# A change to a kernel

A Trainium2 kernel in raw Bass. Each change is traced through the code before it is run; then its result is given, and at the end why.

## The inputs

From the reference program:

~~~python
D_MODEL = 1024
BATCH = 1
SEQ = 256
DEPTH = 1
CHUNK = 64
MIX_WIDTH = D_MODEL
ATT_WIDTH = D_MODEL // 2
HD = 64
N_Q = ATT_WIDTH // HD
N_KV = 2
GROUP = N_Q // N_KV
ML_WIDTH = MIX_WIDTH - ATT_WIDTH
ML_H = 4
ML_D = ML_WIDTH // ML_H
CONV_W = 4
ROPE_THETA = 10000.0
ATT_Q_W = N_Q * HD
ATT_KV_W = N_KV * HD
IN_SIZES = (ATT_Q_W, ATT_KV_W, ATT_KV_W, ML_WIDTH, ML_WIDTH, ML_WIDTH, ML_WIDTH, ML_H, ML_H)
IN_WIDTH = ATT_Q_W + 2 * ATT_KV_W + 4 * ML_WIDTH + 2 * ML_H
N_MEM = 256
MEM_HEADS = 4
MEM_HD = D_MODEL // MEM_HEADS
N_EXPERTS = 32
TOP_K = 4
D_FF = D_MODEL
SWIGLU_LIMIT = 7.0
SWIGLU_ALPHA = 1.702
MOE_BLOCK = 256
DEEPNORM_ALPHA = (2.0 * DEPTH) ** 0.25
DEEPNORM_BETA = (8.0 * DEPTH) ** -0.25
LN_EPS = 1e-5
kernel_name = 'hybrid_swa_mlstm_moe_encoder_layer'
_drawn_inputs = setup_inputs
def setup_inputs(seed: int = 0) -> dict:
    key = jax.random.key(seed)
    ks = iter(jax.random.split(key, 32))
    nrm = lambda shape: jax.random.normal(next(ks), shape, jnp.float32)
    L = DEPTH
    beta = DEEPNORM_BETA
    col_scale = np.concatenate([
        np.ones(ATT_Q_W + ATT_KV_W), np.full(ATT_KV_W, beta),
        np.ones(2 * ML_WIDTH), np.full(ML_WIDTH, beta), np.ones(ML_WIDTH + 2 * ML_H)]).astype(np.float32)
    return {
        'x': nrm((BATCH, SEQ, D_MODEL)),
        'mem': nrm((BATCH, N_MEM, D_MODEL)),
        'w_in': nrm((L, D_MODEL, IN_WIDTH)) * (D_MODEL ** -0.5) * jnp.asarray(col_scale),
        'conv_w': nrm((L, CONV_W, 2 * ML_WIDTH)) * (CONV_W ** -0.5),
        'conv_b': 0.02 * nrm((L, 2 * ML_WIDTH)),
        'attn_sinks': 0.5 * nrm((L, N_Q)),
        'b_igate': 0.1 * nrm((L, ML_H)),
        'b_fgate': jnp.linspace(3.0, 6.0, ML_H)[None, :] + 0.1 * nrm((L, ML_H)),
        'mlstm_norm_w': 1.0 + 0.02 * nrm((L, ML_WIDTH)),
        'w_out': nrm((L, MIX_WIDTH, D_MODEL)) * (MIX_WIDTH ** -0.5) * beta,
        'ln1_g': 1.0 + 0.02 * nrm((L, D_MODEL)),
        'ln1_b': 0.02 * nrm((L, D_MODEL)),
        'w_cq': nrm((L, D_MODEL, D_MODEL)) * (D_MODEL ** -0.5),
        'w_ck': nrm((L, D_MODEL, D_MODEL)) * (D_MODEL ** -0.5),
        'w_cv': nrm((L, D_MODEL, D_MODEL)) * (D_MODEL ** -0.5) * beta,
        'w_co': nrm((L, D_MODEL, D_MODEL)) * (D_MODEL ** -0.5) * beta,
        'ln2_g': 1.0 + 0.02 * nrm((L, D_MODEL)),
        'ln2_b': 0.02 * nrm((L, D_MODEL)),
        'w_router': nrm((L, D_MODEL, N_EXPERTS)) * (D_MODEL ** -0.5),
        'b_router': 0.01 * nrm((L, N_EXPERTS)),
        'w_gu': nrm((L, N_EXPERTS, D_MODEL, 2 * D_FF)) * (D_MODEL ** -0.5) * beta,
        'b_gu': 0.02 * nrm((L, N_EXPERTS, 2 * D_FF)),
        'w_down': nrm((L, N_EXPERTS, D_FF, D_MODEL)) * (D_FF ** -0.5) * beta,
        'b_down': 0.02 * nrm((L, N_EXPERTS, D_MODEL)),
        'ln3_g': 1.0 + 0.02 * nrm((L, D_MODEL)),
        'ln3_b': 0.02 * nrm((L, D_MODEL)),
    }
def setup_inputs(seed=0):
    import zlib
    import numpy as np
    out = dict(_drawn_inputs(seed))
    spreads = {}
    factors = {'conv_b': 8.0,
     'attn_sinks': 56.068,
     'b_igate': 64.0,
     'mlstm_norm_w': 23.522,
     'b_router': 7.414,
     'b_gu': 8.0,
     'b_down': 6.277,
     'ln3_g': 8.03,
     'ln3_b': 7.986}
    for name, (base, spread) in spreads.items():
        noise = np.random.default_rng([zlib.crc32(name.encode()), seed]).standard_normal(out[name].shape)
        drawn = base * np.exp(spread * noise) if base else spread * noise
        out[name] = __import__('jax').numpy.asarray(drawn.astype(out[name].dtype))
    for name, factor in factors.items():
        out[name] = (out[name] * factor).astype(out[name].dtype)
    return out
~~~

## The kernel

This version passes the check below. Parts that the changes do not touch are left out, as marked.

~~~python
from contextlib import ExitStack
import concourse.bass as bass
from concourse import mybir
F32 = mybir.dt.float32
BF16 = mybir.dt.bfloat16
I32 = mybir.dt.int32
U32 = mybir.dt.uint32
ALU = mybir.AluOpType
ACT = mybir.ActivationFunctionType
AX_X = mybir.AxisListType.X
P = 128
D = 1024
SEQ = 256
TT = SEQ // P
# ... lines 15 to 27 left out
N_EXP = 32
TOP_K = 4
# ... lines 30 to 41 left out
SLOTS = 32
GROUPS = P // SLOTS
Q = D // GROUPS
MAX_PASSES = N_EXP + (SEQ * TOP_K) // (SLOTS + 1) + 2
EXP_CHUNKS = 6
UNROLL = 2
LOOPS = N_EXP // UNROLL
SLOT = 4096
RING = 12
FRONT_SLOTS = 6
PIECES = ["akav", "mq", "mk", "mo", "mv", "aq", "ck0", "ck1", "cv1", "wo0", "wo1", "cv0", "cq0", "cq1", "co0", "co1"]
# ... lines 53 to 55 left out
HEAVY_AT = RANK_AT.index(UNROLL)
UNITS_PER_EXPERT = EXP_CHUNKS // 2
# ... lines 58 to 68 left out
def layer_program(nc, x, memT, x_kv, w_mq, w_in, conv_p, early, early_par, late, w_out, ln_p, ln2_cols, w_cq, w_ck, w_cv, w_co,
                  w_router, b_router, w_gu, b_gu, w_down, b_down, out):
    with ExitStack() as ctx:
# ... lines 72 to 83 left out
        wk = sb("wk", [P, 3424])
        psum = [ctx.enter_context(nc.psum_tensor(f"bank{i}", [P, 512], F32)) for i in range(8)]
        def slot_words(i):
            return ring[:, i * SLOT:(i + 1) * SLOT]
        half = SLOT // 2
        S6, S7, S8, S9, S10, S11 = (slot_words(i) for i in range(6, 12))
        memV = S8[:, 0:half].rearrange("p (t n) -> p t n", t=2)
        ebuf = S8[:, half:SLOT]
        memK = S9[:, 0:half].rearrange("p (k t) -> p k t", k=KT)
        memT_sb = S9[:, half:SLOT].rearrange("p (k t) -> p k t", k=KT)
        qbuf = S10[:, 0:half]
        early_c = S10[:, half:half + E_W]
        head = ring[:, RING * SLOT - KT * HEAD_W:].rearrange("p (k n) -> p k n", k=KT)
        xk, kv_w = head[:, :, 0:SEQ], head[:, :, SEQ:HEAD_W]
        tT = S11[:, 0:half].rearrange("p (k t) -> p k t", k=KT)
# ... lines 99 to 104 stand in the diff
        cqT = qbuf.rearrange("p (m t) -> p m t", m=8)
        decay = ebuf[:, 0:1536].rearrange("p (b h t) -> p b h t", b=3, h=ML_H)
        av = ebuf[:, 1536:2048].rearrange("p (c d) -> p c d", c=4)
        cPT = ebuf.rearrange("p (m h t) -> p m h t", m=2, h=MEM_H)
        cP = S10[:, half:SLOT].rearrange("p (h t m) -> p h t m", h=MEM_H, t=TT)
        sigq = S6[:, 0:2048].rearrange("p (m t) -> p m t", m=8)
        prob = S6[:, 0:2048].rearrange("p (t h k) -> p t h k", t=TT, h=N_Q)
        probT = S6[:, 2048:4096].rearrange("p (t h q) -> p t h q", t=TT, h=N_Q)
        row_parts = S6[0:ROWS, 2048:2560].bitcast(BF16).rearrange("p (t h s) -> p t h s", t=TT, h=ML_H)
        value_parts = S6[:, 2560:2572].bitcast(BF16)
        rest = S6[:, 2576:2592].rearrange("p (i c) -> p i c", i=2)
        ident_b, ones_b = S6[:, 2592:2656].bitcast(BF16), S6[:, 2656:2720].bitcast(BF16)
# ... lines 117 to 134 left out
        bdown3 = route_c[:, 0:4 * P].bitcast(BF16)
# ... lines 136 to 179 left out
        xg = wk[:, 0:256].rearrange("p (b g s) -> p b g s", b=2, g=GROUPS)
        xg_second = sm[:, 0:256].rearrange("p (b g s) -> p b g s", b=2, g=GROUPS)
        xrows = wk[:, 256:256 + Q]
# ... lines 183 to 190 left out
        actT = wk[:, 1920:1920 + 2 * P].rearrange("p (b g s) -> p b g s", b=2, g=GROUPS)
# ... lines 192 to 198 left out
        ysb = wk[:, 2176:2688]
        onehot = wk[:, 2176:2432].rearrange("p (j e) -> p j e", j=8)
        tmp8 = wk[:, 2432:2688].rearrange("p (j e) -> p j e", j=8)
        scatT = wk[:, 2688:2944]
        no_rows = wk[:, 2688:2944].bitcast(BF16)
        own_count, keys, beaten, placed, pos_row, earlier, npass_row, npass_own = (wk[:, 512 + 32 * i:544 + 32 * i] for i in range(8))
# ... lines 205 to 213 left out
        first, last = wk[:, 2960:2961], wk[:, 2961:2962]
# ... lines 215 to 246 left out
        lst = sm[:, 220:244].rearrange("p (t c s) -> p t c s", t=TT, c=2)
# ... lines 248 to 256 left out
        unit_landed = [sem(f"unit_landed{i}") for i in range(UNROLL * UNITS_PER_EXPERT)]
        slot_landed = {i: sem(f"slot_landed{i}") for i in (*range(FRONT_SLOTS), *range(FRONT_SLOTS, RING, 2))}
# ... lines 259 to 291 left out
        osel_ready, bias_used = sem("osel_ready"), sem("bias_used")
        centred, scaled_rows, lnm_ready = sem("centred"), sem("scaled_rows"), sem("lnm_ready")
        high_ready, high_taken = sem("high_ready"), sem("high_taken")
        bdown_split, bdown_moved = sem("bdown_split"), sem("bdown_moved")
        chunk_used = [sem(f"chunk_used{c}") for c in range(EXP_CHUNKS)]
        hot_ready, hotg_ready, gath_done, xg_ready = sem("hot_ready"), sem("hotg_ready"), sem("gath_done"), sem("xg_ready")
        gcl_ready, sgm_ready, act_ready = sem("gcl_ready"), sem("sgm_ready"), sem("act_ready")
        scT_done, scT_ready, aT_done, aT_ready = sem("scT_done"), sem("scT_ready"), sem("aT_done"), sem("aT_ready")
        y_ready, scattered = sem("y_ready"), sem("scattered")
        xrows_ready, xgT_done = sem("xrows_ready"), sem("xgT_done")
# ... lines 302 to 304 left out
        half_landed, quarter_landed = sem("half_landed"), sem("quarter_landed")
        y_low = sem("y_low")
        weighted, spread_ready, scale_ready, shifted = sem("weighted"), sem("spread_ready"), sem("scale_ready"), sem("shifted")
# ... lines 308 to 316 left out
        def chunk_slot(u, c):
            return UNIT_SLOT[u * UNITS_PER_EXPERT + c // 2] + c % 2
        front_loads = [len(range(s, len(PIECES), FRONT_SLOTS)) - (s == 0) if s < FRONT_SLOTS else 0 for s in range(RING)]
# ... lines 320 to 350 left out
        def _(sp):
# ... lines 352 to 354 left out
            def load_piece(n, piece):
# ... lines 356 to 359 left out
                sp.dma_start(slot_view(s, width), columns(w, c0, width)).then_inc(slot_landed[s], 16)
            for piece in LOAD_ORDER:
                if piece == "mq":
                    mq_words = slot_words(front_slot("mq")[0])
                    sp.dma_start(mq_words[:, 0:half], w_mq[:, 0:half]).then_inc(mq_half, 16)
                    sp.dma_start(mq_words[:, half:SLOT], w_mq[:, half:SLOT]).then_inc(slot_landed[front_slot("mq")[0]], 16)
# ... lines 366 to 370 left out
            def load_piece_of_expert(e, c):
                src = w_gu[e, c // 2] if c < 4 else w_down[e]
                landed = unit_landed[e * UNITS_PER_EXPERT + c // 2] if c % 2 else slot_landed[chunk_slot(e, c)]
                sp.dma_start(slot_words(chunk_slot(e, c)), src[:, (c % 2) * SLOT:(c % 2) * SLOT + SLOT]).then_inc(landed, 16)
            def load_unit(e, u, i):
                at = UNIT_SLOT[u * UNITS_PER_EXPERT + i] * SLOT
                src = w_gu[bass.ds(e, 1), i].rearrange("o p n -> (o p) n") if i < 2 else w_down[bass.ds(e, 1)].rearrange("o p n -> (o p) n")
                sp.dma_start(ring[:, at:at + 2 * SLOT], src).then_inc(unit_landed[u * UNITS_PER_EXPERT + i], 16)
# ... lines 379 to 399 left out
            def load_last_pieces(e, i, used):
                at = UNIT_SLOT[UNITS_PER_EXPERT + i]
                src = w_gu[bass.ds(e, 1), i].rearrange("o p n -> (o p) n") if i < 2 else w_down[bass.ds(e, 1)].rearrange("o p n -> (o p) n")
                sp.wait_ge(chunk_used[2 * i], used)
                sp.nop(nofuse=True)
                sp.dma_start(slot_words(at), src[:, 0:SLOT]).then_inc(slot_landed[at], 16)
                sp.wait_ge(chunk_used[2 * i + 1], used)
                sp.nop(nofuse=True)
                done = unit_landed[UNITS_PER_EXPERT + i]
                if i < 2:
                    sp.dma_start(slot_words(at + 1), src[:, SLOT:2 * SLOT]).then_inc(done, 16)
                else:
                    cuts = (0, half, half + half // 2, SLOT)
                    for lo, hi, landed in zip(cuts, cuts[1:], (half_landed, quarter_landed, done)):
                        sp.dma_start(slot_words(at + 1)[:, lo:hi], src[:, SLOT + lo:SLOT + hi]).then_inc(landed, 16)
            def load_later(e0, ending=False):
                passes_till = [sp.value_load(cum_i[0:1, bass.ds(e0 + (u - UNROLL), 1)], min_val=1, max_val=MAX_PASSES) for u in range(UNROLL)]
                experts = [sp.value_load(eid_i[0:1, bass.ds(e0 + u, 1)], min_val=0, max_val=N_EXP - 1) for u in range(UNROLL)]
                for u in range(UNROLL):
                    for i in range(UNITS_PER_EXPERT):
# ... lines 420 to 422 left out
                        sp.wait_ge(chunk_used[2 * i], passes_till[u])
                        sp.wait_ge(chunk_used[2 * i + 1], passes_till[u])
                        sp.nop(nofuse=True)
                        load_unit(experts[u], u, i)
            def load_in_pieces(e, u, i, used):
                at = UNIT_SLOT[u * UNITS_PER_EXPERT + i]
                src = w_gu[bass.ds(e, 1), i].rearrange("o p n -> (o p) n") if i < 2 else w_down[bass.ds(e, 1)].rearrange("o p n -> (o p) n")
                for h in range(2):
                    sp.wait_ge(chunk_used[2 * i + h], used)
                    sp.nop(nofuse=True)
                    landed = unit_landed[u * UNITS_PER_EXPERT + i] if h else slot_landed[at]
                    sp.dma_start(slot_words(at + h), src[:, h * SLOT:h * SLOT + SLOT]).then_inc(landed, 16)
# ... lines 435 to 448 left out
            sp.wait_ge(chunk_used[0], sp.value_load(cum_i[0:1, N_EXP - UNROLL:N_EXP - UNROLL + 1], min_val=1, max_val=MAX_PASSES))
            sp.dma_start(ln3p, ln_p[2:3].to_broadcast([P, 2 * D])).then_inc(ln_landed[2], 16)
# ... lines 451 to 455 left out
            sp.dma_start(out[P:2 * P, 512:D], res[:, 1, 512:D]).then_inc(stored, 16)
            sp.wait_ge(final_ready, 2)
            sp.dma_start(out[0:P, 512:D], normal_rows[:, 512:D]).then_inc(stored, 16)
            sp.wait_ge(stored, 32 * TT)
        @block.gpsimd
        def _(pool):
            steps_done = [0]
            def link(ins):
                steps_done[0] += 1
                ins.then_inc(pool_step, 1)
                pool.wait_ge(pool_step, steps_done[0])
# ... lines 467 to 477 left out
            low = slice(2 * N_EXP, P)
            link(nc.gpsimd.tensor_copy(bgu3[low, :], bgu_rest[low, :]))
            link(nc.gpsimd.tensor_tensor(bgu_raw[low, :], bgu_rest[low, :], bgu3[low, :], ALU.subtract))
            nc.gpsimd.tensor_copy(bgu3[low, :], bgu_raw[low, :]).then_inc(bgu_split, 1)
# ... lines 482 to 491 left out
            nc.gpsimd.memset(scatT, 0.0).then_inc(scT_ready, 1)
# ... lines 493 to 498 left out
            for i in range(2):
                s, n = front_slot(f"cv{i}")
                pool.wait_ge(slot_landed[s], 16 * n)
# ... lines 502 to 522 left out
            nc.gpsimd.tensor_tensor(low_cols, low_cols, lnp[:, D:D + 512], ALU.add).then_inc(x2_ready, 1)
            pool.wait_ge(tables_ready, 1)
            nc.gpsimd.tensor_copy(bdown3, bdown_parts).then_inc(bdown_moved, 1)
        @block.tensor
        def _(pe):
            mm = nc.tensor.matmul
# ... lines 529 to 535 left out
            def landed(piece):
                s, n = front_slot(piece)
                pe.wait_ge(slot_landed[s], 16 * n)
                return slot_view(s, SOURCE[piece][2])
            def project_T(u, rhs, between=None):
# ... lines 541 to 547 left out
                for m in range(4):
                    if between and m == 3:
                        between()
                    if u == "mq" and m == 2:
                        pe.wait_ge(slot_landed[front_slot(u)[0]], 16)
# ... lines 553 to 564 left out
            for k in range(KT):
# ... lines 566 to 568 left out
                for t in range(TT):
                    ins = mm(b1[:, VG * t:VG * t + VG], xk[:, k, t * P:(t + 1) * P], w[:, k, P:KV_W], start=k == 0 and t == 0, stop=k == KT - 1,
                             skip_group_check=True)
# ... lines 572 to 578 left out
            mm(psum[4][:, 20:24], tri, logf[:, 1, :], start=False, stop=True).then_inc(cum_ready, 1)
            def turn_parts(n):
                pe.wait_ge(parts_ready, n)
                mm(psum[7][0:ROWS, 0:P], value_parts, ident_b, start=True, stop=True).then_inc(turned, 1)
# ... lines 583 to 788 left out
            def add_rows(t, d):
                mm(psum[2 * t + d][:], scaled_ident, res[:, t, d * 512:(d + 1) * 512], start=False, stop=False, skip_group_check=True)
# ... lines 791 to 824 left out
            mm(psum[5][:], rstd_diag, res[:, 1, 512:D], start=False, stop=True).then_inc(high_ready, 1)
# ... lines 826 to 829 left out
            mm(psum[4][:, 32:64], strict, selm[:, 1, :], start=False, stop=True).then_inc(rank_ready, 1)
# ... lines 831 to 833 left out
            pe.wait_ge(scT_ready, 1)
            open_sum(0, 0)
            def strip(bank, g):
                return psum[bank][SLOTS * g:SLOTS * g + SLOTS, :]
            def gather(first=False):
                for t in range(TT):
                    if first and t == 1:
                        pe.wait_ge(x2_ready, 1)
                        pe.wait_ge(high_taken, 1)
                    for g in range(GROUPS):
                        ins = mm(strip(6, g)[:, 0:Q], hot[:, t, :], res[:, t, Q * g:Q * g + Q],
                                 start=t == 0, stop=t == 1, skip_group_check=True)
                ins.then_inc(gath_done, 1)
            def transpose_gathered():
# ... lines 848 to 863 stand in the diff
            sel = osel.to_broadcast([P, SLOTS])
            def half_columns(cols, g):
                return cols.rearrange("p (h n) -> p h n", h=2)[:, :, Q * g:Q * g + Q]
            def hidden(bank, g):
                return strip(bank, g).rearrange("p (h n) -> p h n", h=2)
            def open_hidden(bank):
                for g in range(GROUPS):
                    mm(hidden(bank, g), sel, half_columns(bgu3[:], g), start=True, stop=False, skip_group_check=True)
            def gate_and_up(bank, rows, words, c):
                w = words.rearrange("p (j n) -> p j n", j=2)
                for kk in range(2):
                    for g in range(GROUPS):
                        ins = mm(hidden(bank, g), rows[:, kk, c, :], half_columns(w[:, kk, :], g), start=False, stop=2 * c + kk == KT - 1,
                                 skip_group_check=True)
                return ins
            def transpose_gates(j):
                pe.wait_ge(hotg_ready, j + 1)
                for t in range(TT):
                    ins = nc.tensor.transpose(psum[7][:, t * P:(t + 1) * P], hotg[:, t].rearrange("p f s -> p (f s)"), ident)
                ins.then_inc(scT_done, 1)
            def transpose_act(j):
                pe.wait_ge(act_ready, j + 1)
                for b in range(2):
                    ins = nc.tensor.transpose(psum[4][:, b * P:(b + 1) * P], act.rearrange("p (q b) -> p b q", b=2)[:, b, :], ident)
                ins.then_inc(aT_done, 1)
            def open_rows():
                for d in range(2):
                    ins = mm(strip(7, 2 * d), sel, bdown3[:, 512 * d:512 * d + 512], start=True, stop=False, skip_group_check=True)
                ins.then_inc(bias_used, 1)
# ... lines 893 to 905 stand in the diff
            passes = pe.alloc_register("passes")
            pe.reg_mov(passes, 0)
            pe.wait_ge(order_ready, 1)
            passes_of_first = pe.value_load(npass_i[0:1, 0:1], min_val=1, max_val=SEQ // SLOTS)
# ... lines 910 to 925 stand in the diff
                    return slot_words(s)
                pe.wait_ge(aT_ready, j + 1)
                pe.wait_ge(osel_ready, j + 1)
# ... lines 929 to 936 stand in the diff
                scatter()
                transpose_gates(j)
                transpose_act(j)
                pe.wait_ge(hot_ready, j + 2)
                gather()
                pe.wait_ge(aT_ready, j + 2)
# ... lines 943 to 971 stand in the diff
                    s = chunk_slot(u, c)
                    if c % 2 == 0:
                        pe.wait_ge(slot_landed[s], 16 * (front_loads[s] + loads))
                        pe.wait_ge(unit_landed[u * UNITS_PER_EXPERT + c // 2], it * 16 + 16)
                    return slot_words(s)
                pe.wait_ge(aT_ready, j + 1)
                pe.wait_ge(osel_ready, j + 1)
                pe.wait_ge(xg_ready, j + 1)
                open_hidden(4)
                pe.wait_ge(hot_ready, j + 2)
                gather()
                w = chunk(0)
                gate_and_up(4, xg, w, 0).then_inc(chunk_used[0], 1)
                pe.wait_ge(xrows_ready, j + 2)
                transpose_gathered()
                open_hidden(6)
                pe.wait_ge(xg_ready, j + 2)
                gate_and_up(6, xg_second, w, 0).then_inc(chunk_used[0], 1)
                pe.wait_ge(y_ready, j + 1)
                pe.wait_ge(scT_ready, j + 1)
                scatter()
                transpose_gates(j)
                for c in range(1, 4):
                    w = chunk(c)
                    gate_and_up(4, xg, w, c).then_inc(chunk_used[c], 1)
                    gate_and_up(6, xg_second, w, c).then_inc(chunk_used[c], 1)
                transpose_act(j)
                pe.wait_ge(aT_ready, j + 2)
                pe.wait_ge(scT_ready, j + 2)
                open_rows()
                low, high = chunk(4), chunk(5)
                for g in range(GROUPS):
                    ins = down_both(low, high, g)
                ins.then_inc(chunk_used[5], 1)
                pe.wait_ge(y_ready, j + 2)
# ... lines 1007 to 1009 left out
                pe.wait_ge(hot_ready, j + 3)
                gather()
                pe.wait_ge(aT_ready, j + 3)
                pe.wait_ge(osel_ready, j + 2)
                pe.wait_ge(scT_ready, j + 3)
                open_rows()
                for g in range(GROUPS):
                    if g == 2:
                        pe.wait_ge(xrows_ready, j + 3)
                        transpose_gathered()
                    ins = down_both(low, high, g)
                ins.then_inc(chunk_used[5], 1)
                pe.reg_add(passes, passes, 2)
            def keep_warm(n):
                for _ in range(n):
# ... lines 1025 to 1033 stand in the diff
            with pe.Fori(0, passes_at(slice(1, 2), 2), 2):
                two_passes(0, 1, 1)
            heavy_turn = HEAVY_AT // UNROLL
            with pe.Fori(1, heavy_turn) as it:
                for u in range(UNROLL):
                    all_passes(it, u)
            for u in range(UNROLL):
                if u == HEAVY_AT % UNROLL:
                    with pe.Fori(0, passes_at(slice(HEAVY_AT, HEAVY_AT + 1), 2), 2):
                        two_passes(heavy_turn, u, 2)
                else:
                    all_passes(heavy_turn, u)
# ... lines 1046 to 1060 stand in the diff
                mm(psum[6 + i][:], ident, shifts[:, 512 * i:512 * i + 512], start=True, stop=False)
            keep_warm(5)
            pe.wait_ge(spread_ready, 2)
            for i in range(2):
                pe.wait_ge(weighted, i + 1)
                mm(psum[6 + i][:], rstd_last, res[:, 0, 512 * i:512 * i + 512], start=False, stop=True).then_inc(shifted, 1)
        @block.scalar
        def _(act_e):
            steps_done = [0]
            af = nc.scalar.activation
            def link(ins):
                steps_done[0] += 1
                ins.then_inc(act_step, 1)
                act_e.wait_ge(act_step, steps_done[0])
# ... lines 1075 to 1088 left out
            af(av[CHUNK:P, 2, :], vals[0:CHUNK, 1, :], ACT.Copy).then_inc(taken["akav"], 1)
            wait_taken(act_e, "akav")
            SWAP = [(32 * i, 32 * (i ^ 1)) for i in range(4)]
            for d, o in SWAP:
                af(akrot[d:d + 32, :], akT[o:o + 32, CHUNK:], ACT.Copy).then_inc(krot_ready, 1)
            act_e.wait_ge(slot_landed[front_slot("mq")[0]], 16)
# ... lines 1095 to 1106 left out
            def take_T(u, dst, which=(0, 1)):
                wait_unit(act_e, u)
                for i in which:
                    af(dst[:, 2 * i:2 * i + 2, :], unit_banks(u)[i][:].rearrange("p (m t) -> p m t", m=2), ACT.Copy).then_inc(taken[u], 1)
# ... lines 1111 to 1120 left out
            for d, o in SWAP:
                af(qrot[d:d + 32], aqT[o:o + 32], ACT.Copy).then_inc(qrot_ready, 1)
# ... lines 1123 to 1126 left out
            def copy_values(t, bank):
                af(mv1[:, t, :, 0:P], bank[:].rearrange("p (h d) -> p h d", h=ML_H), ACT.Copy).then_inc(mo_copied, 1)
            act_e.wait_ge(mo_product, 1)
            af(sigo[:, 0, :], psum[2][:], ACT.Copy).then_inc(mo_copied, 1)
# ... lines 1131 to 1155 left out
            def take_products(u, stages):
                wait_unit(act_e, u)
                for stage, bank in zip(stages, unit_banks(u)):
                    af(stage, bank[:], ACT.Copy).then_inc(taken[u], 1)
            take_products("cvA", [values[0][0]])
            for t in range(TT):
                act_e.wait_ge(pT_ready, t + 1)
                for i in range(2):
                    af(probT[:, t, 4 * i:4 * i + 4, :], psum[4 + 2 * t + i][:].rearrange("p (h q) -> p h q", h=4), ACT.Copy).then_inc(pT_read, 1)
# ... lines 1165 to 1169 left out
            def take_transposed(u, t, halves):
                wait_unit(act_e, u)
                for i in halves:
                    af(tT[:, 4 * i:4 * i + 4, t * P:(t + 1) * P], unit_banks(u)[i][:].rearrange("p (k t) -> p k t", k=4), ACT.Copy).then_inc(taken[u], 1)
            act_e.wait_ge(wo_product, 4)
            act_e.dma_start(lnp, ln_p[0:1].to_broadcast([P, 2 * D])).then_inc(ln_landed[0], 16)
# ... lines 1176 to 1183 left out
            def copy_query(t, i, bank):
                af(queries[t][i], bank[:].rearrange("p (m t) -> p m t", m=4), ACT.Copy).then_inc(cq_copied, 1)
# ... lines 1186 to 1200 left out
            for h in range(MEM_H):
                act_e.wait_ge(cpT_ready, h + 1)
                af(cPT[:, :, h, :], psum[4 + h][:].rearrange("p (m t) -> p m t", m=2), ACT.Copy).then_inc(cpT_read, 1)
# ... lines 1204 to 1206 left out
            act_e.dma_start(lnp, ln_p[1:2].to_broadcast([P, 2 * D])).then_inc(ln_landed[1], 16)
# ... lines 1208 to 1210 left out
            af(tT[:, 0:4, P:2 * P], unit_banks("x2T1")[0][:].rearrange("p (k t) -> p k t", k=4), ACT.Copy).then_inc(low_taken, 1)
            rstd(TT, 1)
            wait_unit(act_e, "x2T1")
            af(tT[:, 4:8, P:2 * P], unit_banks("x2T1")[1][:].rearrange("p (k t) -> p k t", k=4), ACT.Copy).then_inc(taken["x2T1"], 1)
            act_e.wait_ge(centred, 1)
            act_e.wait_ge(rstd_ready, 2)
            af(res[:, 1, 0:512], res[:, 1, 0:512], ACT.Copy, scale=lrs[:, 1:2]).then_inc(scaled_rows, 1)
            af(rstd_diag, ident, ACT.Copy, scale=lrs[:, 1:2]).then_inc(spread_ready, 1)
            act_e.wait_ge(high_ready, 1)
            af(res[:, 1, 512:D], psum[5][:], ACT.Copy).then_inc(high_taken, 1)
            act_e.wait_ge(gath_done, 1)
            af(xrows, psum[6][:, 0:Q], ACT.Copy).then_inc(xrows_ready, 1)
            act_e.wait_ge(xgT_done, 1)
            af(wk[:, 0:2 * P], psum[5][:, 0:2 * P], ACT.Copy).then_inc(xg_ready, 1)
# ... lines 1225 to 1229 left out
            def passes_till(place, least):
                return act_e.value_load(cum_i[0:1, place:place + 1], min_val=least, max_val=MAX_PASSES - N_EXP + least)
            def sigmoid(j):
                act_e.wait_ge(gcl_ready, j + 1)
                af(sgm, gcl, ACT.Sigmoid, scale=SWIGLU_ALPHA).then_inc(sgm_ready, 1)
            def gates(j):
                act_e.wait_ge(scT_done, j + 1)
                af(scatT, psum[7][:, 0:SEQ], ACT.Copy).then_inc(scT_ready, 1)
            def gathered(j, columns):
                act_e.wait_ge(gath_done, j + 1)
                af(xrows, psum[6][:, 0:Q], ACT.Copy).then_inc(xrows_ready, 1)
# ... lines 1241 to 1250 stand in the diff
                gathered(j + 1, wk[:, 0:2 * P])
                rows_out(j)
            def two_passes(j):
                gathered(j + 1, sm[:, 0:2 * P])
                gates(j)
                sigmoid(j)
                sigmoid(j + 1)
                rows_out(j)
                gates(j + 1)
                gathered(j + 2, wk[:, 0:2 * P])
                rows_out(j + 1)
            till_first = passes_till(0, 1)
            with act_e.Fori(0, till_first) as j:
                one_pass(j)
            till_second = passes_till(1, 3)
            with act_e.Fori(till_first, till_second, 2) as j:
                two_passes(j)
            till_heavy = passes_till(HEAVY_AT - 1, HEAVY_AT + 1)
            with act_e.Fori(till_second, till_heavy) as j:
                one_pass(j)
# ... lines 1271 to 1278 stand in the diff
            act_e.wait_ge(scale_ready, 1)
            af(rstd_last, ident, ACT.Copy, scale=lrs[:, 0:1]).then_inc(spread_ready, 1)
            for i in range(2):
                act_e.wait_ge(shifted, i + 1)
                af(normal_rows[:, 512 * i:512 * i + 512], psum[6 + i][:], ACT.Copy).then_inc(final_ready, 1)
        @block.vector
        def _(dve):
            steps_done = [0]
            v = nc.vector
            def link(ins):
                steps_done[0] += 1
                ins.then_inc(dve_step, 1)
                dve.wait_ge(dve_step, steps_done[0])
# ... lines 1292 to 1307 left out
            v.tensor_copy(akT[:, CHUNK:], unit_banks("akav")[0][:, 0:SEQ]).then_inc(taken["akav"], 1)
# ... lines 1309 to 1375 left out
            for nm in ("mo", "mv"):
                s, n = front_slot(nm)
                dve.wait_ge(slot_landed[s], 16 * n)
# ... lines 1379 to 1421 left out
            def add_values(t, bank):
                vals = mv1[:, t, :, 0:P]
                v.tensor_tensor(vals, vals, bank[:].rearrange("p (h d) -> p h d", h=ML_H), ALU.add).then_inc(mo_added, 1)
# ... lines 1425 to 1464 left out
            for piece in ("wo0", "wo1"):
                s, n = front_slot(piece)
                dve.wait_ge(slot_landed[s], 16 * n)
# ... lines 1468 to 1472 left out
            def statistics(t):
# ... lines 1474 to 1476 left out
                v.bn_aggr(lag[:, t, :], lst[:, t].rearrange("p c s -> p (c s)")).then_inc(var_ready, 1)
# ... lines 1478 to 1524 left out
            v.bn_aggr(lag[:, 0, :], lst[:, 0].rearrange("p c s -> p (c s)")).then_inc(var_ready, 1)
# ... lines 1526 to 1536 left out
            v.bn_aggr(lag[:, 1, :], lst[:, 1].rearrange("p c s -> p (c s)")).then_inc(var_ready, 1)
            for t in range(TT):
                normalise(t, 0, normed)
            for piece in ("cq0", "cq1"):
                s, n = front_slot(piece)
                dve.wait_ge(slot_landed[s], 16 * n)
# ... lines 1543 to 1555 left out
            def add_query(t, i, bank):
                v.tensor_tensor(queries[t][i], queries[t][i], bank[:].rearrange("p (m t) -> p m t", m=4), ALU.add).then_inc(cq_added, 1)
# ... lines 1558 to 1568 left out
            v.tensor_copy(osel, first_sel).then_inc(osel_ready, 1)
            for piece in ("co0", "co1"):
                s, n = front_slot(piece)
                dve.wait_ge(slot_landed[s], 16 * n)
# ... lines 1573 to 1642 left out
            v.scalar_tensor_tensor(out=res[:, 0, :], in0=res[:, 0, :], scalar=lrs[:, 0:1], in1=lnp[:, D:2 * D], op0=ALU.mult, op1=ALU.add).then_inc(normed, 1)
# ... lines 1644 to 1648 left out
            v.bn_aggr(lag[:, 1, :], lst[:, 1].rearrange("p c s -> p (c s)")).then_inc(var_ready, 1)
# ... lines 1650 to 1677 left out
            v.tensor_tensor(hot, hot, bc(selm[:, :, 0:1], [P, TT, SLOTS]), ALU.mult).then_inc(hot_ready, 1)
# ... lines 1679 to 1682 left out
            v.memset(nwt[:, 14:15], 0.0).then_inc(aT_ready, 1)
# ... lines 1684 to 1728 left out
            v.tensor_scalar(nwt[:, 12:13], rel[:, 0:1], 0.0, None, ALU.mult).then_inc(y_ready, 1)
# ... lines 1730 to 1734 left out
            def sum_tokens():
                for t in range(TT):
                    ins = v.reduce_sum(hot[:, t, :], eq[:, t].rearrange("p k s -> p s k"), AX_X)
                ins.then_inc(hot_ready, 1)
# ... lines 1739 to 1746 left out
            def mark_expert(chain):
                chain(v.tensor_scalar(began, first, 0.0, None, ALU.is_le))
                v.scalar_tensor_tensor(out=osel, in0=last, scalar=0.0, in1=began, op0=ALU.is_gt, op1=ALU.mult).then_inc(osel_ready, 1)
# ... lines 1750 to 1756 left out
            dve.wait_ge(bdown_moved, 1)
            dve.wait_ge(tables_ready, 1)
            def passes_till(place, least):
                return dve.value_load(cum_i[0:1, place:place + 1], min_val=least, max_val=MAX_PASSES - N_EXP + least)
            STEPS = 7
            loop_base = steps_done[0]
            def one_pass(j, bank=4):
                count = [0]
                def chain(ins):
                    count[0] += 1
                    ins.then_inc(dve_step, 1)
                    dve.wait_ge(dve_step, j * STEPS + (loop_base + count[0]))
                dve.wait_ge(gath_done, j + 1)
                mark_tokens(chain)
                sum_tokens()
                dve.wait_ge(chunk_used[3], j + 1)
                v.tensor_scalar(gcl, psum[bank][:, 0:Q], LIMIT, None, ALU.min).then_inc(gcl_ready, 1)
                chain(v.tensor_scalar(ucl, psum[bank][:, Q:2 * Q], LIMIT, -LIMIT, ALU.min, ALU.max))
                dve.wait_ge(sgm_ready, j + 1)
                chain(v.tensor_tensor(sgm, sgm, gcl, ALU.mult))
                v.scalar_tensor_tensor(out=act, in0=ucl, scalar=1.0, in1=sgm, op0=ALU.add, op1=ALU.mult).then_inc(act_ready, 1)
                dve.wait_ge(aT_done, j + 1)
                v.tensor_copy(actT, psum[4][:, 0:2 * P].rearrange("p (b g s) -> p b g s", b=2, g=GROUPS)).then_inc(aT_ready, 1)
                dve.wait_ge(scT_done, j + 1)
                dve.wait_ge(hot_ready, j + 2)
                mark_gates(chain)
                dve.wait_ge(bias_used, j + 1)
                mark_expert(chain)
                assert count[0] == STEPS
            till_first = passes_till(0, 1)
            with dve.Fori(0, till_first) as j:
                one_pass(j)
            till_second = passes_till(1, 3)
            with dve.Fori(till_first, till_second, 2) as j:
                one_pass(j)
                one_pass(j + 1, bank=6)
            till_heavy = passes_till(HEAVY_AT - 1, HEAVY_AT + 1)
            with dve.Fori(till_second, till_heavy) as j:
                one_pass(j)
            past_heavy = passes_till(HEAVY_AT, HEAVY_AT + 3)
# ... lines 1797 to 1824 stand in the diff
            dve.wait_ge(scale_ready, 1)
            for i in range(2):
                c = slice(512 * i, 512 * i + 512)
                v.scalar_tensor_tensor(out=res[:, 1, c], in0=res[:, 1, c], scalar=lrs[:, 1:2], in1=ln3p[:, D + 512 * i:D + 512 * i + 512], op0=ALU.mult,
                                       op1=ALU.add).then_inc(last_ready, 1)
def tables():
    import numpy as np
    f = np.float32
    inv = (f(1.0) / (f(10000.0) ** (np.arange(0, HD, 2, dtype=f) / f(HD)))).astype(f)
    ang = np.arange(SEQ, dtype=f)[:, None] * inv[None, :]
# ... lines 1835 to 1892 left out
~~~

## The check

Each version is built for the chip and then run in the instruction-level simulator with its race detector on. The run must end, and the outputs must be finite and agree with the reference within bounds. A version can fail by a data race, a semaphore race, a deadlock, NaN or inf, wrong values, a read of memory that it has not written, or a refusal by the build. The simulator fills memory that was never written with NaN and refuses most reads of bytes that still belong to an earlier tile.

## Change 1, to the kernel above

~~~diff
--- before.py
+++ after.py
@@ -99,6 +99,7 @@
         lnp = S11[:, half:SLOT]
         ln3p = S6[:, 0:2 * D]
         normal_rows, rstd_last = S6[:, 2 * D:3 * D], S6[:, 3 * D:3 * D + P]
+        ysb_high = S6[:, 3 * D + P:3 * D + P + 512]
         aqT = qbuf[:, 0:1024].rearrange("p (m t) -> p m t", m=4)
         mqT = qbuf[:, 1024:2048].rearrange("p (m t) -> p m t", m=4)
         hm = qbuf[:, 1024:2048].rearrange("p (t h d) -> p t h d", t=TT, h=ML_H)
@@ -848,16 +849,14 @@
                 for b in range(2):
                     ins = nc.tensor.transpose(psum[5][:, b * P:(b + 1) * P], xrows.rearrange("p (q b) -> p b q", b=2)[:, b, :], ident)
                 ins.then_inc(xgT_done, 1)
-            def scatter(last=None):
+            def scatter():
                 for t in range(TT):
                     for d in range(2):
-                        if last is not None and t == 0:
-                            pe.wait_ge((y_low, y_ready)[d], last + d)
                         r = slice(64 * d, 64 * d + 64)
-                        ins = mm(psum[2 * t + d][:], scatT[r, t * P:(t + 1) * P], ysb[r, :], start=False, stop=last is not None,
-                                 skip_group_check=True)
-                        if last is not None:
-                            ins.then_inc(scattered, 1)
+                        mm(psum[2 * t + d][:], scatT[r, t * P:(t + 1) * P], ysb[r, :], start=False, stop=False, skip_group_check=True)
+            def scatter_half(t, d):
+                y = (ysb, ysb_high)[d]
+                mm(psum[2 * t + d][:], scatT[:, t * P:(t + 1) * P], y, start=False, stop=True, skip_group_check=True).then_inc(scattered, 1)
             pe.wait_ge(hot_ready, 1)
             gather(first=True)
             wait_taken(pe, "logit")
@@ -893,13 +892,22 @@
             def down(words, g, d):
                 wd = words.rearrange("p (g b n) -> p g b n", g=GROUPS, b=2)
                 for b in range(2):
-                    ins = mm(strip(7, 2 * d + b), actT[:, b, g, :], wd[:, g, b, :], start=g == 0 and b == 1, stop=g == GROUPS - 1, skip_group_check=True)
+                    ins = mm(strip(7, 2 * d + b), actT[:, b, g, :], wd[:, g, b, :], start=g == 0 and b == 1, stop=g == GROUPS - 1,
+                             skip_group_check=True)
                 if d == 0 and g == GROUPS - 1:
                     ins.then_inc(chunk_used[4], 1)
                 return ins
             def down_both(low, high, g):
                 down(low, g, 0)
                 return down(high, g, 1)
+            def open_half(bank, d):
+                return mm(strip(bank, 0), sel, bdown3[:, 512 * d:512 * d + 512], start=True, stop=False, skip_group_check=True)
+            def down_half(bank, words, g):
+                wd = words.rearrange("p (g b n) -> p g b n", g=GROUPS, b=2)
+                for b in range(2):
+                    f = 2 * (g % 2) + b
+                    ins = mm(strip(bank, f), actT[:, b, g, :], wd[:, g, b, :], start=g < 2 and f > 0, stop=g >= 2, skip_group_check=True)
+                return ins
             open_sum(0, 1)
             open_sum(1, 0)
             pe.wait_ge(bgu_split, 1)
@@ -910,16 +918,10 @@
             pe.wait_ge(xrows_ready, 1)
             transpose_gathered()
             open_sum(1, 1)
-            def expert_pass(it, u, loads, ending=False):
+            def expert_pass(it, u, loads):
                 j = pe.snap(passes, min_val=0, max_val=MAX_PASSES)
                 def chunk(c):
                     s = chunk_slot(u, c)
-                    if ending and c >= 2:
-                        if c % 2 == 0:
-                            pe.wait_ge(slot_landed[s], 16 * (front_loads[s] + 3))
-                        else:
-                            pe.wait_ge(unit_landed[u * UNITS_PER_EXPERT + c // 2], it * 16 + 16)
-                        return slot_words(s)
                     if c % 2 == 0:
                         pe.wait_ge(slot_landed[s], 16 * (front_loads[s] + loads))
                         pe.wait_ge(unit_landed[u * UNITS_PER_EXPERT + c // 2], it * 16 + 16)
@@ -929,8 +931,6 @@
                 open_hidden(4)
                 pe.wait_ge(xg_ready, j + 1)
                 for c in range(4):
-                    if ending and c > 1:
-                        keep_warm(4)
                     gate_and_up(4, xg, chunk(c), c).then_inc(chunk_used[c], 1)
                 pe.wait_ge(y_ready, j + 1)
                 pe.wait_ge(scT_ready, j + 1)
@@ -943,29 +943,67 @@
                 pe.wait_ge(scT_ready, j + 2)
                 pe.wait_ge(bdown_moved, 1)
                 open_rows()
-                low = chunk(4)
-                if ending:
-                    for g in range(GROUPS):
-                        down(low, g, 0)
-                    pe.wait_ge(xrows_ready, j + 2)
-                    transpose_gathered()
-                    high = slot_words(chunk_slot(u, 5))
-                    pe.wait_ge(half_landed, 16)
-                    down(high, 0, 1)
-                    down(high, 1, 1)
-                    pe.wait_ge(quarter_landed, 16)
-                    down(high, 2, 1)
-                    chunk(5)
-                    ins = down(high, 3, 1)
-                else:
-                    high = chunk(5)
-                    for g in range(GROUPS):
-                        if g == 2:
-                            pe.wait_ge(xrows_ready, j + 2)
-                            transpose_gathered()
-                        ins = down_both(low, high, g)
+                low, high = chunk(4), chunk(5)
+                for g in range(GROUPS):
+                    if g == 2:
+                        pe.wait_ge(xrows_ready, j + 2)
+                        transpose_gathered()
+                    ins = down_both(low, high, g)
                 ins.then_inc(chunk_used[5], 1)
                 pe.reg_add(passes, passes, 1)
+            def last_expert_pass(it, u):
+                j = pe.snap(passes, min_val=0, max_val=MAX_PASSES)
+                e = pe.snap(ended, min_val=0, max_val=SEQ // SLOTS - 1)
+                def chunk(c):
+                    s = chunk_slot(u, c)
+                    if c < 2:
+                        if c == 0:
+                            pe.wait_ge(slot_landed[s], 16 * (front_loads[s] + 2))
+                            pe.wait_ge(unit_landed[u * UNITS_PER_EXPERT], it * 16 + 16)
+                    elif c % 2 == 0:
+                        pe.wait_ge(slot_landed[s], 16 * (front_loads[s] + 3))
+                    elif c == 3:
+                        pe.wait_ge(unit_landed[u * UNITS_PER_EXPERT + 1], it * 16 + 16)
+                    return slot_words(s)
+                pe.wait_ge(aT_ready, j + 1)
+                pe.wait_ge(osel_ready, j + 1)
+                pe.wait_ge(y_ready, j + 1)
+                open_hidden(4)
+                pe.wait_ge(xg_ready, j + 1)
+                for c in range(4):
+                    if c == 3:
+                        keep_warm(4)
+                    gate_and_up(4, xg, chunk(c), c).then_inc(chunk_used[c], 1)
+                transpose_gates(j)
+                transpose_act(j)
+                pe.wait_ge(hot_ready, j + 2)
+                gather()
+                pe.wait_ge(aT_ready, j + 2)
+                pe.wait_ge(scT_ready, j + 2)
+                pe.wait_ge(bdown_moved, 1)
+                open_half(7, 0)
+                open_half(4, 1).then_inc(bias_used, 1)
+                low, high = chunk(4), chunk(5)
+                for g in range(GROUPS):
+                    ins = down_half(7, low, g)
+                ins.then_inc(chunk_used[4], 1)
+                pe.wait_ge(half_landed, 16)
+                down_half(4, high, 0)
+                down_half(4, high, 1)
+                pe.wait_ge(y_low, e + 1)
+                scatter_half(0, 0)
+                pe.wait_ge(quarter_landed, 16)
+                down_half(4, high, 2)
+                pe.wait_ge(unit_landed[u * UNITS_PER_EXPERT + 2], it * 16 + 16)
+                down_half(4, high, 3).then_inc(chunk_used[5], 1)
+                scatter_half(1, 0)
+                pe.wait_ge(y_ready, j + 2)
+                scatter_half(0, 1)
+                scatter_half(1, 1)
+                pe.wait_ge(xrows_ready, j + 2)
+                transpose_gathered()
+                pe.reg_add(passes, passes, 1)
+                pe.reg_add(ended, ended, 1)
             def two_passes(it, u, loads):
                 j = pe.snap(passes, min_val=0, max_val=MAX_PASSES)
                 def chunk(c):
@@ -1025,9 +1063,9 @@
                     mm(psum[5][:, Q:2 * Q], ident, late_c[:, 0:Q], start=True, stop=True)
             def passes_at(place, least=1):
                 return pe.value_load(npass_i[0:1, place], min_val=least, max_val=SEQ // SLOTS)
-            def all_passes(it, u, ending=False):
+            def all_passes(it, u):
                 with pe.Fori(0, passes_at(bass.ds(it * UNROLL + u, 1))):
-                    expert_pass(it, u, 2, ending)
+                    expert_pass(it, u, 2)
             with pe.Fori(0, passes_of_first):
                 expert_pass(0, 0, 1)
             pe.wait_ge(tables_ready, 1)
@@ -1046,15 +1084,19 @@
             with pe.Fori(heavy_turn + 1, LOOPS - 1) as it:
                 for u in range(UNROLL):
                     all_passes(it, u)
-            for u in range(UNROLL):
-                if u == UNROLL - 1:
-                    for t in range(TT):
-                        for d in range(2):
-                            add_rows(t, d)
-                all_passes(LOOPS - 1, u, ending=u == UNROLL - 1)
-            total = pe.snap(passes, min_val=1, max_val=MAX_PASSES)
-            pe.wait_ge(scT_ready, total + 1)
-            scatter(last=total)
+            for u in range(UNROLL - 1):
+                all_passes(LOOPS - 1, u)
+            for t in range(TT):
+                for d in range(2):
+                    add_rows(t, d)
+            before_last = pe.snap(passes, min_val=1, max_val=MAX_PASSES)
+            pe.wait_ge(y_ready, before_last + 1)
+            pe.wait_ge(scT_ready, before_last + 1)
+            scatter()
+            ended = pe.alloc_register("ended")
+            pe.reg_mov(ended, 0)
+            with pe.Fori(0, passes_at(slice(N_EXP - 1, N_EXP))):
+                last_expert_pass(LOOPS - 1, UNROLL - 1)
             shifts = ln3p[:, D:2 * D]
             pe.wait_ge(ln_landed[2], 16)
             for i in range(2):
@@ -1241,10 +1283,8 @@
                 act_e.wait_ge(xgT_done, j + 1)
                 af(columns, psum[5][:, 0:2 * P], ACT.Copy).then_inc(xg_ready, 1)
             def rows_out(j):
-                act_e.wait_ge(chunk_used[4], j + 1)
-                af(ysb[0:64], psum[7][0:64, :], ACT.Copy).then_inc(y_low, 1)
                 act_e.wait_ge(chunk_used[5], j + 1)
-                af(ysb[64:P], psum[7][64:P, :], ACT.Copy).then_inc(y_ready, 1)
+                af(ysb, psum[7][:], ACT.Copy).then_inc(y_ready, 1)
             def one_pass(j):
                 sigmoid(j)
                 gates(j)
@@ -1271,8 +1311,20 @@
             past_heavy = passes_till(HEAVY_AT, HEAVY_AT + 3)
             with act_e.Fori(till_heavy, past_heavy, 2) as j:
                 two_passes(j)
-            with act_e.Fori(past_heavy, passes_till(N_EXP - 1, N_EXP + 2)) as j:
+            till_last = passes_till(N_EXP - 2, N_EXP + 1)
+            with act_e.Fori(past_heavy, till_last) as j:
                 one_pass(j)
+            with act_e.Fori(till_last, passes_till(N_EXP - 1, N_EXP + 2)) as j:
+                sigmoid(j)
+                gates(j)
+                act_e.wait_ge(gath_done, j + 2)
+                af(xrows, psum[6][:, 0:Q], ACT.Copy).then_inc(xrows_ready, 1)
+                act_e.wait_ge(chunk_used[4], j + 1)
+                af(ysb, psum[7][:], ACT.Copy).then_inc(y_low, 1)
+                act_e.wait_ge(chunk_used[5], j + 1)
+                af(ysb_high, psum[4][:], ACT.Copy).then_inc(y_ready, 1)
+                act_e.wait_ge(xgT_done, j + 2)
+                af(wk[:, 0:2 * P], psum[5][:, 0:2 * P], ACT.Copy).then_inc(xg_ready, 1)
             nc.scalar.preload_act_table_set(EXP_LN)
             rstd(2 * TT, 0)
             rstd(2 * TT, 1)
@@ -1797,28 +1849,37 @@
             with dve.Fori(till_heavy, past_heavy, 2) as j:
                 one_pass(j)
                 one_pass(j + 1, bank=6)
-            with dve.Fori(past_heavy, passes_till(N_EXP - 1, N_EXP + 2)) as j:
+            till_last = passes_till(N_EXP - 2, N_EXP + 1)
+            with dve.Fori(past_heavy, till_last) as j:
                 one_pass(j)
+            ended = dve.alloc_register("ended")
+            dve.reg_mov(ended, 0)
+            with dve.Fori(till_last, passes_till(N_EXP - 1, N_EXP + 2)) as j:
+                one_pass(j)
+                e = dve.snap(ended, min_val=0, max_val=SEQ // SLOTS - 1)
+                for t in range(TT):
+                    dve.wait_ge(scattered, e * 4 + (t + 1))
+                    v.bn_stats(lst[:, t, 0, :], psum[2 * t][:])
+                dve.reg_add(ended, ended, 1)
+            n = dve.snap(ended, min_val=1, max_val=SEQ // SLOTS)
             tail = [0]
             def link(ins):
                 tail[0] += 1
                 ins.then_inc(tail_step, 1)
                 dve.wait_ge(tail_step, tail[0])
             for t in range(TT):
-                for i in range(2):
-                    dve.wait_ge(scattered, 2 * t + i + 1)
-                    ins = v.bn_stats(lst[:, t, i, :], psum[2 * t + i][:])
-                link(ins)
+                dve.wait_ge(scattered, n * 4 + (t - 1))
+                link(v.bn_stats(lst[:, t, 1, :], psum[2 * t + 1][:]))
                 v.bn_aggr(lag[:, t, :], lst[:, t].rearrange("p c s -> p (c s)")).then_inc(var_ready, 1)
             dve.wait_ge(ln_landed[2], 16)
             def centre(t, i):
                 c = slice(512 * i, 512 * i + 512)
                 return v.scalar_tensor_tensor(out=res[:, t, c], in0=psum[2 * t + i][:], scalar=lag[:, t, 0:1], in1=ln3p[:, c], op0=ALU.subtract, op1=ALU.mult)
             dve.wait_ge(var_ready, 2 * TT + TT)
-            for i in range(2):
-                centre(0, i).then_inc(weighted, 1)
+            centre(0, 0).then_inc(weighted, 1)
             dve.wait_ge(lnlog_ready, 2 * TT + TT)
             newton(lrs, lag[:, :, 1], 2, nwt[:, 8:10]).then_inc(scale_ready, 1)
+            centre(0, 1).then_inc(weighted, 1)
             for i in range(2):
                 ins = centre(1, i)
             link(ins)
~~~

### Trace

1. Hunks in order.
- H1: new `ysb_high` = S6[:, 3200:3712].
- H2: `scatter()` loses `last`; new `scatter_half(t, d)` contracts all 128 partitions into bank 2t+d and increments `scattered`.
- H3: `down` reformatted; new `open_half`, `down_half` (strip f = 2*(g%2)+b).
- H4, H5: `ending` branches leave `expert_pass`.
- H6: new `last_expert_pass` on banks 4, 5, 6, 7 and 0 to 3, register `ended`.
- H7, H8: `all_passes` loses `ending`; `add_rows`, one `scatter()`, then the last loop.
- H9: `rows_out` becomes one copy of bank 7 after `chunk_used[5]`; `y_low` leaves it.
- H10: ScalarE loop for the last expert: `xrows`, `ysb` (`y_low`), `ysb_high` (`y_ready`), `wk[:, 0:256]`.
- H11: VectorE loop for the last expert with `bn_stats` of banks 0 and 2; new tail waits; `centre(0, 1)` moved after `newton`.

2. Space. `ln3p` covers words 0 to 2048 of S6, `normal_rows` 2048 to 3072, `rstd_last` 3072 to 3200. `ysb_high` ends at 3712, below 4096, overlapping none. Its writer follows `chunk_used[5]` at j+1, later than the `chunk_used[0]` wait that frees S6 for `ln3p`. The `UNIT_SLOT` table is left out.

3. Accumulation flags. The Trainium skill, page "PSUM — Partial Sum Buffer", states that a first matmul clears written-bits over the bank for the quadrants it writes only. `open_half` starts strip 0 with the bias. g=0: f=0 adds, f=1 starts. g=1: f=2, f=3 start. g=2, 3 add to strips 0,1 and 2,3. Each quadrant is started once, and all 128 partitions by 512 columns are written before the copies. `scatter_half` sums four strips through `scatT`; `hotg` is transposed as "(f s)" and the old `scatter` summed two strips per half with rows 0:64 and 64:128 alike, so the four f blocks carry the same gates. The bias enters once per half. Values agree.

4. `y_low` and `scattered` counts. `y_low` now rises only in the last loop: trip e gives e+1, and TensorE waits e+1. `scattered` order per trip: (0,0), (1,0), (0,1), (1,1). VectorE waits 4e+1, 4e+2 for banks 0, 2. Tail with n=1: waits 3 and 4 for banks 1, 3. These match. `y_ready` starts at 1 and pass j makes it j+2.

5. `scatter()` before the loop, J = `before_last`. It waits `y_ready` J+1 and `scT_ready` J+1. Does ScalarE overwrite `scatT` or `ysb` early? `gates(J)` waits `scT_done` J+1, from `transpose_gates(J)`, issued later on TensorE; the Trainium skill, page "TensorE: Matmul & The Clock Gate", states that matmuls complete in program order. The `ysb` copy waits `chunk_used[4]` J+1, later still. Bank 7: `transpose_gates(J)` follows `y_ready` J+1, the copy out of bank 7. Closed by these waits.

6. Bank 4 in the last pass. `open_half(4, 1)` follows `aT_ready` j+2, the VectorE copy of `actT` out of bank 4. The `ysb_high` copy waits `chunk_used[5]`, on the last `down_half`. The next `open_hidden(4)` waits `y_ready` j+1. Bank 7: `open_half(7, 0)` follows `scT_ready` j+2; the next trip's `transpose_gates` follows `y_low` e+1. `bias_used` sits on the later of the two bias matmuls, so `osel` is safe.

7. Deadlock, trip j. ScalarE: `sigmoid` needs `chunk_used[3]`, `gates` needs `scT_done` j+1, `xrows` needs `gath_done` j+2, then `chunk_used[4]`, `[5]`, then `xgT_done` j+2. TensorE gives these in the same order, and `transpose_gathered` comes last after `xrows_ready` j+2. `hot_ready` j+2 comes at the start of VectorE `one_pass(j)`. VectorE then waits `scattered`, which needs nothing further from it. No cycle.

8. Waits lost with the removed `ending` block: `half_landed`, `quarter_landed`, `unit_landed` and slot waits all return; c=1 is covered by the c=0 wait, c=2 and 4 wait `front_loads + 3`, c=3 waits unit 1, and `unit_landed[...+2]` precedes g=3. The old `rows_out` lost only the split.

9. Bank 5. `keep_warm(4)` at c=3 writes bank 5 columns 256:512 after `xg_ready` j+1, the ScalarE read of bank 5. After the loop, `keep_warm(5)` writes the same columns. ScalarE's final copy reads `psum[5][:, 0:2 * P]` after `xgT_done` j+2. In the old code the final scatter waited `y_ready` total+1, from `rows_out`, which ScalarE ran after `gathered`, so the bank 5 read was complete before `keep_warm(5)`. Now that copy is last in the ScalarE body, after the `y_ready` increment, and `transpose_gathered()` is the last TensorE instruction of the loop. Between it and `keep_warm(5)` TensorE has only `wait_ge(ln_landed[2], 16)` and two matmuls into banks 6 and 7. No `xg_ready` wait appears in lines 1046 to 1061. `ln_landed[2]` comes from a DMA issued after `chunk_used[0]`, unrelated to this copy. So TensorE writes bank 5 on all 128 partitions while ScalarE, released by `xgT_done`, reads bank 5. The same PSUM page states that two engines on one bank and quadrant collide even at disjoint columns. Nothing orders this pair, and in time they overlap: the copy starts just as the transposes end.

10. Other neighbours after the loop. The shift matmul into bank 6 follows `xrows_ready` j+2; into bank 7 follows `y_low`. Both are ordered.

11. A second trip of the last expert. `bn_stats` of bank 0 after `scattered` 4e+1 increments nothing. The next trip's `scatter_half(0, 0)` follows `aT_ready` j+3, raised by a later VectorE instruction; the vector queue is first-in first-out, so that increment covers this `bn_stats`. The statistics are overwritten, the final trip giving the full sums.

12. Tail on VectorE. `lst[:, t, 0]` is written in the loop without its own increment; `bn_aggr` follows `link` on a later `bn_stats` of the same engine, as the old pair did with one link after both. `centre(0, 1)` after `newton` keeps `weighted` at 1 then 2; `spread_ready` 2 needs `scale_ready`, given before. `lrs` and `lag` waits stand.

13. Build. Loop-register expressions `e * 4 + (t + 1)` and `n * 4 + (t - 1)` are nonnegative; operands are legal: ScalarE reads PSUM, `scatT[:, ...]` and `y` span 128 partitions, output 512 columns. `stop=True` repeated on banks 0 to 3 carries `skip_group_check`.

14. Weighing. Counts, values and progress hold. The fault is step 9: the final ScalarE read of bank 5 and the `keep_warm(5)` writes to bank 5 have no ordering on any schedule, a bank conflict on disjoint columns. The uncertainty is whether the detector flags same-bank accesses with disjoint bytes. The forecast is a data race on bank 5.

Verdict before the run: it fails with a data race (chance of passing: 38 in 100).

### Result

The version failed with a data race.

~~~text
PsumBankConflict: PSUM bank conflict (core 0): Activation READ(bank5) and the earlier PE WRITE(bank5) both use PSUM bank 5, partitions 0-31, and nothing orders them: the earlier instruction is PE instruction #4347 and engine Activation is only synchronized with PE instructions through #4340.
Prior Instruction I-2734 :  PE Matmult out=[dt.float32@bank5_set+256:[[512, 128], [1, 256]]] in=[dt.float32@late_c_set:[[396, 128], [1, 256]], dt.float32@late_c_set:[[396, 128], [1, 128]]] start_tensor_calc=True stop_tensor_calc=True tile_size=(128, 128) tile_position=(0, 0) 
Current Instruction I-3143 : ACT Activation wait:S[xgT_done]>=R[Activation_tmp_3134] out=[dt.float32@wk_set:[[3424, 128], [1, 256]]] in=[dt.float32@bank5_set:[[512, 128], [1, 256]], 0, 1, 0] func=ActivationFunctionType.Copy  update:S[xg_ready]++1
~~~

## Why change 1 failed

Another version passed the same check. Against the failing version (the hunks that bear on the fault; one other is left out):

~~~diff
--- before.py
+++ after.py
@@ -987,6 +987,8 @@
                 for g in range(GROUPS):
                     ins = down_half(7, low, g)
                 ins.then_inc(chunk_used[4], 1)
+                pe.wait_ge(xrows_ready, j + 2)
+                transpose_gathered()
                 pe.wait_ge(half_landed, 16)
                 down_half(4, high, 0)
                 down_half(4, high, 1)
@@ -1000,8 +1002,6 @@
                 pe.wait_ge(y_ready, j + 2)
                 scatter_half(0, 1)
                 scatter_half(1, 1)
-                pe.wait_ge(xrows_ready, j + 2)
-                transpose_gathered()
                 pe.reg_add(passes, passes, 1)
                 pe.reg_add(ended, ended, 1)
             def two_passes(it, u, loads):
@@ -1321,10 +1321,10 @@
                 af(xrows, psum[6][:, 0:Q], ACT.Copy).then_inc(xrows_ready, 1)
                 act_e.wait_ge(chunk_used[4], j + 1)
                 af(ysb, psum[7][:], ACT.Copy).then_inc(y_low, 1)
+                act_e.wait_ge(xgT_done, j + 2)
+                af(wk[:, 0:2 * P], psum[5][:, 0:2 * P], ACT.Copy).then_inc(xg_ready, 1)
                 act_e.wait_ge(chunk_used[5], j + 1)
                 af(ysb_high, psum[4][:], ACT.Copy).then_inc(y_ready, 1)
-                act_e.wait_ge(xgT_done, j + 2)
-                af(wk[:, 0:2 * P], psum[5][:, 0:2 * P], ACT.Copy).then_inc(xg_ready, 1)
             nc.scalar.preload_act_table_set(EXP_LN)
             rstd(2 * TT, 0)
             rstd(2 * TT, 1)
~~~

The last ScalarE trip ends with `af(wk[:, 0:2 * P], psum[5][:, 0:2 * P], ACT.Copy)`, released by `xgT_done` and placed after the `y_ready` increment. TensorE ends the loop with `transpose_gathered()` and two `pe.reg_add` lines, waits only on `ln_landed[2]`, issues two shift matmuls, then `keep_warm(5)` writes `psum[5][:, Q:2 * Q]`. No TensorE wait there covers the copy. The message names I-2734 (bank 5 from column 256, input `late_c`) and I-3143. The gap from #4340 to #4347 is 7, which fits 2 shift matmuls plus 5 warm-ups, so the writer is likely the fifth. The rule stands in the Trainium skill, page "PSUM — Partial Sum Buffer", and the message agrees: two engines on one bank and quadrant must be ordered even at disjoint columns.

The original kernel had `keep_warm(5)` too. There the final scatter waited for `y_ready` at `total` + 1, raised by `rows_out`, which ScalarE ran after `gathered`. The repair restores that order: `transpose_gathered()` moves up behind `chunk_used[4]`, and the bank 5 copy moves ahead of the `ysb_high` copy, so `pe.wait_ge(y_ready, j + 2)` precedes `keep_warm(5)` and follows the read. This is a cure, not a silencing.

By that page a chip raises a collision error, status 1004, if the two accesses overlap in time; whether they overlap was not run.

The trace in hindsight. Step 9 decided it: it named both accesses and the lost `y_ready` wait. Two phrases there are false. "the last TensorE instruction of the loop" and "has only" omit the two `pe.reg_add` lines that follow; they order nothing. Its overlap in time was a guess, not run. The message settles the doubt of step 14: disjoint columns, 0:256 against 256:512, are reported. Step 2 rested on the left-out `UNIT_SLOT`, step 3 on the left-out `hotg` layout, step 13 on a guess about the builder, step 12 on the old code. The printed hunks of the passing version do not touch the step 11 `bn_stats`, and one hunk is left out; no run shows whether the last expert takes a second trip.

To carry over. When a ScalarE read of a PSUM bank moves behind the increment that TensorE last waits on, follow TensorE past the end of the loop to its next write to that bank. Filler matmuls such as `keep_warm` on other columns of the bank count too.
